# A change to a kernel

A Trainium2 kernel in Tile. Each change is traced through the code before it is run; then its result is given, and at the end why.

## The inputs

From the reference program:

~~~python
D_MODEL = 1024
BATCH = 1
SEQ = 1024
DEPTH = 1
FOX_HEADS = 8
FOX_HEAD_DIM = 128
FOX_WIDTH = FOX_HEADS * FOX_HEAD_DIM
FOX_BLOCK = 128
GDN_HEADS = 8
GDN_HEAD_K = 128
GDN_HEAD_V = 128
GDN_K_WIDTH = GDN_HEADS * GDN_HEAD_K
GDN_V_WIDTH = GDN_HEADS * GDN_HEAD_V
GDN_CONV = 4
GDN_CONV_CH = 2 * GDN_K_WIDTH + GDN_V_WIDTH
GDN_CHUNK = 64
D_FF = 2816
FFN_CONV = 3
EPS = 1e-6
IN_SIZES = (FOX_WIDTH, FOX_WIDTH, FOX_WIDTH, FOX_HEADS,
            GDN_K_WIDTH, GDN_K_WIDTH, GDN_V_WIDTH, GDN_HEADS, GDN_HEADS, GDN_V_WIDTH,
            D_MODEL, D_MODEL)
D_IN = sum(IN_SIZES)
kernel_name = "fox_gdn_parallel_hybrid_convffn"
_drawn_inputs = setup_inputs
def setup_inputs(seed: int = 0) -> dict:
    key = jax.random.key(seed)
    ks = jax.random.split(key, 20)
    L, D = DEPTH, D_MODEL
    nrm = jax.random.normal
    x = nrm(ks[0], (BATCH, SEQ, D), jnp.float32)
    norm_mix = 1.0 + 0.05 * nrm(ks[1], (L, D), jnp.float32)
    w_in = nrm(ks[2], (L, D, D_IN), jnp.float32) * D ** -0.5
    fox_f_bias = 3.0 + 0.5 * nrm(ks[3], (L, FOX_HEADS), jnp.float32)
    gdn_conv_w = nrm(ks[4], (L, GDN_CONV, GDN_CONV_CH), jnp.float32) * GDN_CONV ** -0.5
    gdn_a_log = jnp.log(jax.random.uniform(ks[5], (L, GDN_HEADS), jnp.float32, 1.0, 16.0))
    dt = jnp.exp(jax.random.uniform(ks[6], (L, GDN_HEADS), jnp.float32, math.log(1e-3), math.log(1e-1)))
    gdn_dt_bias = dt + jnp.log(-jnp.expm1(-dt))
    gdn_norm = 1.0 + 0.05 * nrm(ks[7], (L, GDN_HEAD_V), jnp.float32)
    w_branch_fox = nrm(ks[8], (L, FOX_WIDTH, D), jnp.float32) * FOX_WIDTH ** -0.5
    w_branch_gdn = nrm(ks[9], (L, GDN_V_WIDTH, D), jnp.float32) * GDN_V_WIDTH ** -0.5
    w_out = nrm(ks[10], (L, D, D), jnp.float32) * D ** -0.5
    norm_ffn = 1.0 + 0.05 * nrm(ks[11], (L, D), jnp.float32)
    w_up = nrm(ks[12], (L, D, 2 * D_FF), jnp.float32) * D ** -0.5
    ffn_conv_w = nrm(ks[13], (L, FFN_CONV, 2 * D_FF), jnp.float32) * FFN_CONV ** -0.5
    w_down = nrm(ks[14], (L, D_FF, D), jnp.float32) * D_FF ** -0.5
    norm_final = 1.0 + 0.05 * nrm(ks[15], (D,), jnp.float32)
    return {"x": x, "norm_mix": norm_mix, "w_in": w_in, "fox_f_bias": fox_f_bias,
            "gdn_conv_w": gdn_conv_w, "gdn_a_log": gdn_a_log, "gdn_dt_bias": gdn_dt_bias,
            "gdn_norm": gdn_norm, "w_branch_fox": w_branch_fox, "w_branch_gdn": w_branch_gdn,
            "w_out": w_out, "norm_ffn": norm_ffn, "w_up": w_up, "ffn_conv_w": ffn_conv_w,
            "w_down": w_down, "norm_final": norm_final}
def setup_inputs(seed=0):
    import zlib
    import numpy as np
    out = dict(_drawn_inputs(seed))
    spreads = {}
    factors = {'gdn_norm': 3.276}
    for name, (base, spread) in spreads.items():
        noise = np.random.default_rng([zlib.crc32(name.encode()), seed]).standard_normal(out[name].shape)
        drawn = base * np.exp(spread * noise) if base else spread * noise
        out[name] = __import__('jax').numpy.asarray(drawn.astype(out[name].dtype))
    for name, factor in factors.items():
        out[name] = (out[name] * factor).astype(out[name].dtype)
    return out
~~~

## The kernel

This version passes the check below. Parts that the changes do not touch are left out, as marked.

~~~python
from contextlib import ExitStack
import numpy as np
import concourse.bass as bass
import concourse.tile as tile
from concourse import mybir
from concourse.masks import make_identity
F32 = mybir.dt.float32
F32R = mybir.dt.float32r
AF = mybir.ActivationFunctionType
ALU = mybir.AluOpType
AX = mybir.AxisListType
PSUM = bass.MemoryType.PSUM
DRAM = bass.MemoryType.DRAM
P = 128
S = 1024
D = 1024
KD = D // P
NT = S // P
H = 8
NB = S // P
# ... lines 21 to 25 left out
VGW = 262
QSCALE = 128.0 ** -0.5
def take(gen, n):
    for _ in range(n):
        if next(gen, DONE) is DONE:
            return False
    return True
def run(gen):
    while True:
        try:
            next(gen)
        except StopIteration as e:
            return e.value
def finish(gen):
    for _ in gen:
        pass
DONE = object()
class Block:
    def __init__(self, tc, a, out, dbg=None):
        self.tc, self.nc, self.a, self.out, self.dbg = tc, tc.nc, a, out, dbg or {}
# ... lines 46 to 48 left out
    def split(self, hi, lo, src, lo_eng=None):
        nc = self.nc
        nc.scalar.copy(hi, src)
        (lo_eng or nc.vector).tensor_tensor(lo, src, hi.bitcast(F32), ALU.subtract)
    def operand(self, src, lo_eng=None):
        oh = self.wt.tile([P, 512], F32R, tag="oh", bufs=4, name="oh")
        ol = self.wt.tile([P, 512], F32R, tag="ol", bufs=4, name="ol")
        self.split(oh, ol, src, lo_eng or self.nc.gpsimd)
        return oh, ol
    def wload(self, src):
        wr = self.st.tile([P, 1024], F32, tag="wr", bufs=3, name="wr")
        self.nc.sync.dma_start(wr, src)
        return wr
# ... lines 62 to 70 stand in the diff
            for lhs, act, first, last in ((w_h, ah, True, False), (w_h, al, False, False), (w_l, ah, False, True)):
                for j in range(2):
                    sl = slice(j * 512, (j + 1) * 512)
                    nc.tensor.matmul(ps[:, sl], lhs, act[:, k, sl],
                                     start=(first and k == 0), stop=(last and k == KD - 1))
                    yield
        return ps
    def block_product(self, ps, w, b, first):
        (w_h, w_l), (b_h, b_l) = w, b
        for k in range(4):
            sl = slice(k * P, (k + 1) * P)
            for i, (lhs, rhs) in enumerate(((w_h, b_h), (w_h, b_l), (w_l, b_h))):
                self.nc.tensor.matmul(ps, lhs[:, sl], rhs[:, k, :], start=(first and k == 0 and i == 0),
# ... lines 84 to 87 left out
    def strassen_lead(self, jobs, blk):
        banks = [self.bank() for _ in range(2 * len(jobs))]
        lead = list(zip(banks, banks[len(jobs):]))
        for job, (b, a) in zip(jobs, lead):
            w1 = self.wload(job[0])
            yield from self.block_product(a, self.operand(w1[:, 0:512]), blk["11"], True)
            yield from self.block_product(b, self.operand(w1[:, 512:1024]), blk["21"], True)
        return lead
    def strassen(self, jobs, blk, lead=(), pace=1):
# ... lines 97 to 103 left out
        def operands(i, job):
            w1, w2 = self.wload(job[0]), self.wload(job[1])
            a11, a12, a21, a22 = w1[:, 0:512], w1[:, 512:1024], w2[:, 0:512], w2[:, 512:1024]
            if i >= len(lead):
                yield self.operand(a11)
                yield self.operand(a12)
            s1 = comb(a21, a22, ALU.add)
            s2 = comb(s1, a11, ALU.subtract)
            s3 = comb(a11, a21, ALU.subtract)
            s4 = comb(a12, s2, ALU.subtract)
            for t in (s3, s1, s2, a22, s4):
                yield self.operand(t)
        def lookahead(n):
            queue = []
            for i, job in enumerate(jobs):
                for o in operands(i, job):
                    queue.append(o)
                    if len(queue) > n:
                        yield queue.pop(0)
            yield from queue
        def temp(tag):
            return sx.tile([P, 512], F32, tag=tag, bufs=1, name=tag)
        left, right = slice(0, 512), slice(512, 1024)
        ops = lookahead(2)
        rest = []
        def advance():
            n = pace
            while n and rest:
# ... lines 132 to 135 left out
        for i, (_, _, done) in enumerate(jobs):
            c1 = sx.tile([P, S], F32, tag="c", bufs=self.nc_, name="c1")
            if i < len(lead):
                b, a = lead[i]
            else:
                b, a = bank(), bank()
                yield from product(a, next(ops), blk["11"], True)
# ... lines 143 to 145 left out
            if i >= len(lead):
                yield from product(b, next(ops), blk["21"], True)
            v.tensor_tensor(c1[:, left], b, p1, ALU.add)
            advance()
            d = bank()
            yield from product(d, next(ops), blk["t3"], True)
# ... lines 152 to 155 left out
            yield from product(c, next(ops), blk["t1"], True)
            advance()
            yield from product(a, next(ops), blk["t2"], False)
# ... lines 159 to 161 left out
            v.tensor_tensor(u5, c, u, ALU.add)
            c2 = sx.tile([P, S], F32, tag="c", bufs=self.nc_, name="c2")
            v.tensor_tensor(c2[:, right], p7, u5, ALU.add)
            advance()
            yield from product(d, next(ops), blk["t4"], False)
            v.tensor_tensor(c2[:, left], d, u, ALU.add)
            rest.append(done(1, c2))
            advance()
            e = bank()
            yield from product(e, next(ops), blk["22"], True)
            v.tensor_tensor(c1[:, right], e, u5, ALU.add)
            rest.append(done(0, c1))
            advance()
        for r in rest:
            finish(r)
    def blocks(self, pool, names):
        return {n: tuple(pool.tile([P, 4, 512], F32R, name=f"b{n}{x}") for x in "hl") for n in names}
    def block_sums(self, blk, x12, x22, sl, pool):
# ... lines 180 to 182 left out
        def put(n, t):
            self.split(blk[n][0][:, :, sl], blk[n][1][:, :, sl], t, g)
# ... lines 185 to 198 left out
        v.tensor_tensor(t4, t4, part("21", 1), ALU.add)
# ... lines 200 to 202 left out
    def rsqrt(self, out, x, mul, add):
        nc = self.nc
        nc.gpsimd.tensor_scalar(out, x, float(mul), float(add), op0=ALU.mult, op1=ALU.add)
# ... lines 206 to 209 left out
        elif n > 1:
            nh = nh.to_broadcast([out.shape[0], n])
        nc.gpsimd.tensor_tensor(out, out, nh, ALU.pow)
    def run(self):
        tc = self.tc
        def pool(stack, name, **kw):
            return stack.enter_context(tc.tile_pool(name=name, bufs=1, reuse_waits="tile", **kw))
        with ExitStack() as ctx:
            self.cp = ctx.enter_context(tc.tile_pool(name="const", bufs=1))
            self.dr = ctx.enter_context(tc.tile_pool(name="scratch", bufs=1, space=DRAM))
            self.constants()
            ctx.enter_context(tc.manual_schedule(engines={mybir.EngineType.PE}))
            psum, left, right = ExitStack(), ExitStack(), ExitStack()
            def banks(small, mm=0):
                psum.close()
# ... lines 225 to 227 left out
                    self.mm = pool(psum, "ps_mm", space=PSUM)
            banks(8)
            blk = self.blocks(pool(right, "hn", side="right"), ("11", "21", "22"))
            blk = self.head_in(blk, right)
            banks(3, 5)
            self.st = pool(right, "stream", side="right")
            self.wt = pool(right, "weights", side="right")
            self.sx = pool(right, "sums", side="right")
            self.nc_ = 2
            self.project(blk, lambda: pool(left, "fox_in"))
            right.close()
            banks(3)
# ... lines 240 to 256 stand in the diff
            self.sx = pool(left, "sums2")
            self.nc_ = 3
            self.ffn_up(pool(left, "up"), jobs, blk, lead)
            left.close()
            right.close()
            psum.close()
            self.mm = pool(psum, "ps_mm3", space=PSUM)
            self.ffn_down()
            psum.close()
    def constants(self):
        nc, a, cp = self.nc, self.a, self.cp
        self.ident = cp.tile([P, P], F32, name="ident")
# ... lines 269 to 278 left out
    def parameters(self):
        nc, a, cp = self.nc, self.a, self.cp
        def load(name, shape, src):
            t = cp.tile(shape, F32, name=name)
            nc.sync.dma_start(t, src)
            return t
        self.nm = load("nm", [P, KD], a["norm_mix"])
        yield
        self.nf = load("nf", [P, KD], a["norm_ffn"])
        self.cw = load("cw", [P, 24, 4], a["gdn_conv_w"])
        self.fw = load("fw", [P, 2 * KF, 3], a["ffn_conv_w"])
        self.fb = load("fb", [P, H], a["fox_f_bias"].partition_broadcast(P))
        self.al = load("al", [P, H], a["gdn_a_log"].partition_broadcast(P))
        self.db = load("db", [P, H], a["gdn_dt_bias"].partition_broadcast(P))
# ... lines 293 to 303 left out
    def head_in(self, blk, right):
        tc, nc, a = self.tc, self.nc, self.a
        self.vd = self.dr.tile([S, D], F32, name="vd")
        self.sm = self.cp.tile([P, NT, 24], F32, name="sm")
        with tc.tile_pool(name="hin", bufs=1) as pool, ExitStack() as px:
            xp = px.enter_context(tc.tile_pool(name="xin", bufs=1))
            blk = dict(blk, **self.blocks(pool, ("12",)))
            def part(k, t):
                hi, lo = blk[f"{k // 4 + 1}{t // 4 + 1}"]
                sl = slice(t % 4 * P, (t % 4 + 1) * P)
                return hi[:, k % 4, sl], lo[:, k % 4, sl]
            def wgroup(g, eng):
                wh = pool.tile([P, KD * VGW], F32R, tag="vwh", bufs=2, name="vwh")
                wl = pool.tile([P, KD * VGW], F32R, tag="vwl", bufs=2, name="vwl")
                for q in range(4):
                    sl = slice(q * 2 * VGW, (q + 1) * 2 * VGW)
                    wr = pool.tile([P, 2 * VGW], F32, tag="vwr", bufs=4, name="vwr")
                    nc.sync.dma_start(wr, a["w_tok"][g][:, sl])
                    self.split(wh[:, sl], wl[:, sl], wr, eng)
                return wh, wl
            def rows(g, t, wh, wl):
                ps = self.small()
                o = ps[:, 0:VGW]
                for k in range(KD):
# ... lines 328 to 331 left out
                    nc.tensor.matmul(o, lo, w_h, start=False, stop=(k == KD - 1))
# ... lines 333 to 340 left out
            def columns(xn, t):
                tsl = slice(t % 4 * P, (t % 4 + 1) * P)
                for g in range(2):
# ... lines 344 to 351 left out
                    self.split(hi[:, :, tsl], lo[:, :, tsl], tmp)
            def whole(n, sl):
                t = pool.tile([P, 4, P], F32, tag="tw", bufs=2, name="tw")
                hi, lo = blk[n]
                nc.gpsimd.tensor_tensor(t, hi[:, :, sl].bitcast(F32), lo[:, :, sl].bitcast(F32), ALU.add)
                return t
            for t in range(NT):
                xt = xp.tile([P, D], F32, tag="x", bufs=3, name="xt")
                nc.sync.dma_start(xt, a["x"][t * P:(t + 1) * P, :])
                if t == 0:
                    params = self.parameters()
                    take(params, 1)
# ... lines 364 to 366 left out
                elif t == 2:
                    finish(params)
# ... lines 369 to 372 left out
            px.close()
            blk.update(self.blocks(right.enter_context(tc.tile_pool(name="hnt", bufs=1, side="right", reuse_waits="tile")),
                                   ("t1", "t2", "t3", "t4")))
            scalars = self.scalars()
            for g in range(1, NVG):
                w = wgroup(g, nc.gpsimd)
                take(scalars, 1)
                for t in range(NT):
                    rows(g, t, *w)
                    if t % 4 == 2 and g < 3:
                        sl = slice((2 * (g - 1) + t // 4) * P, (2 * (g - 1) + t // 4 + 1) * P)
                        self.block_sums(blk, whole("12", sl), whole("22", sl), sl, pool)
        return {k: v for k, v in blk.items() if k != "12"}
    def scalars(self):
        tc, nc = self.tc, self.nc
        cp = self.cp
        def tl(name, h=H):
# ... lines 390 to 393 left out
        def bc(x, h=H):
            return x.unsqueeze(2).to_broadcast([P, h, NT])
        v = nc.vector
        self.gc, self.egc, self.ngc = tl("gc"), tl("egc"), tl("ngc")
        self.dkl, self.egl, self.beta = tl("dkl"), tl("egl"), tl("beta")
        self.rows_d = self.dr.tile([2 * H * NT, P], F32, name="rows")
        with tc.tile_pool(name="scal", bufs=1) as pool:
            def tw(name):
                return pool.tile([P, 2 * H, NT], F32, name=name)
            z, az, e, u, l, d = (tw(n) for n in ("z", "az", "e", "u", "l", "d"))
            v.tensor_tensor(z[:, 0:H], col(1), bc(self.db), ALU.add)
            v.scalar_tensor_tensor(z[:, H:], col(0), -1.0, bc(self.fb), op0=ALU.mult, op1=ALU.subtract)
            v.scalar_tensor_tensor(az, z, -1.0, z, op0=ALU.mult, op1=ALU.max)
            nc.scalar.activation(e, az, AF.Exp, scale=-1.0)
            v.tensor_scalar(u, e, 1.0, None, op0=ALU.add)
            nc.scalar.activation(l, u, AF.Ln)
            v.tensor_scalar(d, u, -1.0, None, op0=ALU.add)
# ... lines 411 to 413 left out
            v.tensor_tensor(l, l, d, ALU.add)
            v.scalar_tensor_tensor(l, z, 0.0, l, op0=ALU.max, op1=ALU.add)
            coef = pool.tile([P, 2 * H], F32, name="coef")
            nc.gpsimd.memset(coef, -1.0)
            nc.scalar.activation(coef[:, 0:H], self.al, AF.Exp)
            v.tensor_scalar(coef[:, 0:H], coef[:, 0:H], -1.0, None, op0=ALU.mult)
            g = tw("g")
            v.tensor_tensor(g, l, bc(coef, 2 * H), ALU.mult)
# ... lines 422 to 432 left out
            for t in range(1, NT):
                v.tensor_tensor(carry[:, :, t:t + 1], carry[:, :, t - 1:t], tot[:, H:, t - 1:t], ALU.add)
            rt = tw("rt")
            v.tensor_copy(rt[:, 0:H], cum[:, 0:H])
            v.scalar_tensor_tensor(rt[:, H:], cum[:, H:], -1.0, carry, op0=ALU.mult, op1=ALU.subtract)
            v.tensor_copy(self.gc, cum[:, 0:H])
            v.tensor_scalar(self.ngc, self.gc, -1.0, None, op0=ALU.mult)
            nc.scalar.activation(self.egc, self.gc, AF.Exp)
            v.tensor_tensor(self.dkl, tot[:, 0:H], self.gc, ALU.subtract)
            nc.scalar.activation(self.dkl, self.dkl, AF.Exp)
            nc.scalar.activation(self.egl, tot[:, 0:H], AF.Exp)
            nc.scalar.activation(self.beta, col(2), AF.Exp, scale=-1.0)
            v.tensor_scalar(self.beta, self.beta, 1.0, None, op0=ALU.add)
# ... lines 446 to 454 left out
    def row(self, pool, i, tag, bufs, tiles=slice(0, NT)):
# ... lines 456 to 459 left out
    def project(self, blk, fox_pool):
        tc, nc, a = self.tc, self.nc, self.a
        dr, cp = self.dr, self.cp
        def spill(name, n=H):
            return [dr.tile([P, S], F32, name=f"{name}{h}") for h in range(n)]
# ... lines 465 to 467 left out
        self.gt_d = spill("gtd", 2 * KD)
        rk, self.rq, self.brk, self.brk2, self.kbn = (
            cp.tile([P, H, NB], F32, name=n) for n in ("rk", "rq", "brk", "brk2", "kbn"))
        gs = ExitStack()
        pool = gs.enter_context(tc.tile_pool(name="gin", bufs=1, reuse_waits="tile"))
        halves = (slice(0, 512), slice(512, 1024))
        def tanh_half(src, sl, pool, tag):
            th = pool.tile([P, 512], F32, tag=tag, bufs=2 if tag == "th" else 4, name="th")
            nc.scalar.activation(th, src[:, sl], AF.Tanh, scale=0.5)
            return th
        def conv(i, h):
            def gen(_, c):
                w = self.cw[:, i * H + h]
                r = pool.tile([P, S], F32, tag="r", bufs=4, name="r")
                nc.scalar.activation(r, c, AF.Copy, scale=w[:, 3:4])
                yield
                for s in (1, 2, 3):
                    nc.vector.scalar_tensor_tensor(r[:, s:], c[:, :S - s], w[:, 3 - s:4 - s], r[:, s:],
                                                   op0=ALU.mult, op1=ALU.add)
# ... lines 487 to 489 left out
                for t, sl in zip(th, halves):
                    nc.vector.scalar_tensor_tensor(r[:, sl], t, 1.0, r[:, sl], op0=ALU.add, op1=ALU.mult)
                tiles[i, h] = r
                if all((j, h) in tiles for j in range(3)):
                    queue.append(products(h))
# ... lines 495 to 500 left out
        def gate(e):
            def gen(_, c):
                nc.scalar.activation(c, c, AF.Tanh, scale=0.5)
                nc.sync.dma_start(self.gt_d[e], c)
                yield
            return gen
        def gz(h):
            def gen(_, c):
                th = [tanh_half(c, sl, self.sx, "ws") for sl in halves]
                yield
                for t, sl in zip(th, halves):
                    nc.vector.scalar_tensor_tensor(c[:, sl], t, 1.0, c[:, sl], op0=ALU.add, op1=ALU.mult)
                nc.sync.dma_start(self.gz_d[h], c)
            return gen
        def products(h):
            qT, kT, vT = (tiles.pop((i, h)) for i in range(3))
            nc.sync.dma_start(self.kT_d[h], kT)
            gr = [self.row(pool, h, "gr", 2, slice(4 * g, 4 * g + 4)) for g in range(2)]
            def tok(src, g, dst, ssum):
                ps = self.small()
                for j in range(4):
                    n = 4 * g + j
                    nc.tensor.transpose(ps[:, j * P:(j + 1) * P], src[:, n * P:(n + 1) * P], self.ident)
# ... lines 524 to 527 left out
                if ssum is not None:
                    sq = pool.tile([P, P], F32, tag="sq", bufs=1, name="sq")
                    for j in range(4):
                        sl = slice(j * P, (j + 1) * P)
# ... lines 532 to 544 left out
            def inner(src, dst):
                for g in range(2):
                    ps = self.small()
                    for j in range(4):
                        sl = slice((4 * g + j) * P, (4 * g + j + 1) * P)
                        nc.tensor.matmul(ps[:, j * P:(j + 1) * P], kT[:, sl], src[:, sl], start=True, stop=True)
# ... lines 551 to 568 left out
            yield from inner(qT, self.aq_d)
# ... lines 570 to 573 left out
            yield from inner(kT, self.at_d)
            self.rsqrt(rk[:, h], sums[1], 1.0, 4 * EPS)
        def factors():
            v = nc.vector
            v.tensor_scalar(self.rq, self.rq, QSCALE, None, op0=ALU.mult)
            v.tensor_tensor(self.brk, self.beta, rk, ALU.mult)
            v.tensor_tensor(self.brk2, self.brk, rk, ALU.mult)
            v.scalar_tensor_tensor(self.kbn, self.brk2, -1.0, self.egc, op0=ALU.mult, op1=ALU.mult)
            v.tensor_scalar(self.brk, self.brk, 0.5, None, op0=ALU.mult)
        tiles, queue = {}, []
        chunks = [(a["w_gdn"][i * H + h], conv(i, h)) for h in range(H) for i in range(3)]
        for h in range(H):
            chunks += [(a["w_fox"][h], spilled(self.q_d[h])), (a["w_fox"][H + h], spilled(self.k_d[h]))]
        chunks += [(a["w_gate"][e], gate(e)) for e in range(2 * KD)]
        chunks += [(a["w_gz"][h], gz(h)) for h in range(H)]
        jobs = [(w1, w2, lambda i, c, d=(d1, d2): d[i](i, c))
                for (w1, d1), (w2, d2) in zip(chunks[::2], chunks[1::2])]
        heads, wait, inv, fox, left = 0, 36, None, None, len(jobs) * 84
        with ExitStack() as ix:
            for i, _ in enumerate(self.strassen(jobs, blk, pace=3)):
                left -= 1
                if heads < H:
                    if not queue:
                        wait = 36
                    elif wait:
                        wait -= 1
                    elif next(queue[0], DONE) is DONE:
# ... lines 601 to 605 left out
                elif inv is None:
                    gs.close()
                    factors()
                    inv = self.inverse(ix.enter_context(tc.tile_pool(name="inv", bufs=1, reuse_waits="tile")))
                elif fox is None:
                    if i % 20 == 19 and not take(inv, 1):
                        ix.close()
                        fox = self.fox_first(fox_pool())
                elif left < 130 and left % 20 == 0:
                    take(fox, 1)
            finish(fox)
# ... lines 617 to 623 left out
    def inverse(self, ip):
        tc, nc, dr = self.tc, self.nc, self.dr
        Q = 64
        nt = ip.tile([P, Q, Q], F32, name="invn")
        y = ip.tile([P, Q, Q], F32, name="invy")
        br = ip.tile([P, Q], F32, name="invb")
# ... lines 630 to 633 left out
        self.brh = self.cp.tile([Q, H, NB], F32, name="brh")
        yield
        ps = self.small()
# ... lines 637 to 643 left out
        for s in range(2):
            nc.sync.dma_start(br[s * Q:(s + 1) * Q, :], self.br_d[:, s * Q:(s + 1) * Q])
            for h in range(H):
                src = self.at_d[h].rearrange("m (n c) -> n m c", n=NB)
                nc.sync.dma_start(nt[s * Q + h * NB:s * Q + (h + 1) * NB, :, :],
                                  src[:, s * Q:(s + 1) * Q, s * Q:(s + 1) * Q])
# ... lines 650 to 652 left out
        for r in range(4):
            yield
            sl = slice(16 * r, 16 * r + 16)
            nc.vector.tensor_tensor(nt[:, sl], nt[:, sl], br.unsqueeze(1).to_broadcast([P, 16, Q]), ALU.mult)
        yield
        for m in range(Q - 1):
            n, w = m + 1, Q - 1 - m
            cuts = (0, n) if n * w <= 512 else (0, n // 2, n)
            for i0, i1 in zip(cuts, cuts[1:]):
# ... lines 662 to 666 left out
                nc.vector.tensor_tensor(y[:, i0:i1, n:Q], y[:, i0:i1, n:Q], tv, ALU.add)
            yield
        nc.sync.dma_start(self.y_d, y)
        for r in range(4):
            sl = slice(16 * r, 16 * r + 16)
# ... lines 672 to 675 left out
    def fox_load(self, dst, src):
        self.nc.sync.dma_start(dst.bitcast(F32), src)
# ... lines 678 to 683 left out
    def fox_key(self):
        self.split(self.kh, self.kl, self.kl.bitcast(F32), self.nc.gpsimd)
    def fox_values(self):
        raw = self.vl.bitcast(F32)
        self.nc.gpsimd.tensor_copy(self.vf, raw[:, 3::4, :])
        self.split(self.vh, self.vl, raw, self.nc.gpsimd)
    def fox_bias(self, h):
        nc = self.nc
        nc.sync.dma_start(self.cr, self.rows_d[(H + h) * NT:(H + h + 1) * NT, :].rearrange("t c -> (t c)")
# ... lines 693 to 697 left out
    def fox_first(self, pool):
        self.qh, self.ql, self.kh, self.kl = (pool.tile([P, S], F32R, name=n) for n in ("qh", "ql", "kh", "kl"))
        self.cr, self.cd = (pool.tile([P, S], F32, name=n) for n in ("cr", "cd"))
        self.vh, self.vl = (pool.tile([P, NT, P], F32R, name=n) for n in ("vh", "vl"))
        self.vf = pool.tile([P, 2, P], F32, name="vf")
        self.fox_load(self.ql, self.q_d[0])
        self.fox_load(self.kl, self.k_d[0])
        self.fox_bias(0)
        self.fox_load_values(0)
        yield
        self.fox_query()
        yield
        self.fox_key()
        yield
        self.fox_values()
    def fox(self, pool):
        nc, a = self.nc, self.a
# ... lines 715 to 721 stand in the diff
                p = pool.tile([P, n], F32, tag=f"p{t}", name=f"p{t}")
                mx = pool.tile([P, 4], F32, tag="mx", bufs=4, name="mx")
                top = NEG
                for lo in range(0, n, w):
                    sp = self.small()
                    sl = slice(lo, lo + max(w, 2 * P))
                    o = sp[:, 0:sl.stop - lo]
                    nc.tensor.matmul(o, qh[:, tsl], kh[:, sl], start=True, stop=False)
                    nc.tensor.matmul(o, qh[:, tsl], kl[:, sl], start=False, stop=False)
                    nc.tensor.matmul(o, ql[:, tsl], kh[:, sl], start=False, stop=True)
                    for c0, c1, src in ((lo, min(lo + w, t * P), cr), (max(lo, t * P), lo + w, cd)):
                        if c0 >= c1:
                            continue
                        i = (c0 > lo) + 2 * (lo > 0)
                        nc.vector.tensor_tensor_reduce(p[:, c0:c1], sp[:, c0 - lo:c1 - lo], src[:, c0:c1], 1.0, top,
                                                       ALU.add, ALU.max, mx[:, i:i + 1])
                        top = mx[:, i:i + 1]
                    yield
                mm = pool.tile([P, 2], F32, tag="mm", bufs=4, name="mm")
# ... lines 741 to 747 stand in the diff
                pts.append(p)
            def attend(h, half, pts):
                yps = self.ms.tile([P, 512], F32, tag="ya", bufs=1, name="ya")
                last = 4 * half + 3
                queue = []
                def product():
                    j, off, ops = queue.pop(0)
                    for i, (v, p) in enumerate(ops):
                        nc.tensor.matmul(yps[:, off:], v, p[:, off:] if j < last else p,
                                         start=(j == 0 and i == 0), stop=(j == last))
                for j in range(last + 1):
                    t0 = max(j, 4 * half)
                    off = (t0 - 4 * half) * P
                    tp = self.small()
                    for t in range(t0, last + 1):
                        o = (t - 4 * half) * P
                        nc.tensor.transpose(tp[:, o:o + P], pts[t][:, j * P:(j + 1) * P], self.ident)
                    if j < last:
                        ph = pool.tile([P, 512], F32R, tag="ph", bufs=3, name="ph")
                        pl = pool.tile([P, 512], F32R, tag="pl", bufs=3, name="pl")
                        self.split(ph[:, off:], pl[:, off:], tp[:, off:])
                        queue.append((j, off, ((vh[:, j, :], ph), (vh[:, j, :], pl), (vl[:, j, :], ph))))
                    else:
                        pf = pool.tile([P, P], F32, tag="pf", bufs=2, name="pf")
                        nc.scalar.copy(pf, tp[:, off:])
                        queue.append((j, off, ((vf[:, half, :], pf),)))
                    if j >= 2:
                        product()
                    yield
                product()
                yield
                product()
                ye = pool.tile([P, 512], F32, tag="ye", bufs=1, name="ye")
                nc.scalar.copy(ye, yps)
                nc.sync.dma_start(self.yf_d[h][:, half * 512:(half + 1) * 512], ye)
# ... lines 783 to 789 stand in the diff
                    for i, _ in enumerate(attend(h, half, pts)):
                        if h + 1 < H and half == 0:
                            if i == 0:
                                self.fox_load(ql, self.q_d[h + 1])
                                self.fox_load(kl, self.k_d[h + 1])
                                self.fox_bias(h + 1)
                        elif h + 1 < H:
                            if i == 0:
                                self.fox_query()
                            elif i == 3:
                                self.fox_key()
# ... lines 801 to 807 stand in the diff
        if True:
            def view(t):
                return t.rearrange("p (n c) -> p n c", n=NB)
            def prep(h):
                def ld(tag, src, bufs=3):
                    t = pool.tile([P, NB, P], F32, tag=tag, bufs=bufs, name=tag)
                    nc.sync.dma_start(t, view(src))
                    return t
                at = pool.tile([Q, NB, Q], F32, tag="sat", bufs=1, name="sat")
                nc.sync.dma_start(at, view(self.at_d[h])[0:Q, :, Q:P])
                x11 = pool.tile([Q, NB, Q], F32, tag="sx1", bufs=1, name="sx1")
                nc.sync.dma_start(x11, self.x_d[h * NB:(h + 1) * NB].rearrange("n m j -> m n j"))
                x22 = pool.tile([Q, NB, Q], F32, tag="sx2", bufs=1, name="sx2")
                y22 = self.y_d[Q + h * NB:Q + (h + 1) * NB].rearrange("n i c -> i n c")
                nc.sync.dma_start(x22, y22)
                xt = pool.tile([P, NB, P], F32, tag="sxt", bufs=3, name="sxt")
                nc.gpsimd.memset(xt[Q:P, :, 0:Q], 0.0)
                nc.sync.dma_start(xt[0:Q, :, 0:Q], self.y_d[h * NB:(h + 1) * NB].rearrange("n i c -> i n c"))
                nc.sync.dma_start(xt[Q:P, :, Q:P], y22)
                kt = ld("skt", self.kt_d[h])
                kT = ld("skT", self.kT_d[h])
                vb = ld("svt", self.vt_d[h])
                aq = ld("saq", self.aq_d[h])
# ... lines 831 to 838 stand in the diff
                    nc.tensor.matmul(ps[0:Q, n * Q:(n + 1) * Q], at[:, n, :], x11[:, n, :], start=True, stop=True)
                u1 = pool.tile([Q, NB, Q], F32, tag="su1", bufs=1, name="su1")
                nc.vector.tensor_tensor(u1, ps[0:Q].rearrange("p (n c) -> p n c", n=NB), bc(self.brh, Q), ALU.mult)
                yield
                ps = self.small()
                for n in range(NB):
                    nc.tensor.matmul(ps[0:Q, n * Q:(n + 1) * Q], u1[:, n, :], x22[:, n, :], start=True, stop=True)
                nc.vector.tensor_scalar(xt[0:Q, :, Q:P], ps[0:Q].rearrange("p (n c) -> p n c", n=NB), -1.0, None,
                                        op0=ALU.mult)
                ready[h] = (xt, kt, kT, vb, aq, qd)
                yield
            def scan(h):
                xt, kt, kT, vb, aq, qd = ready.pop(h)
                o = self.so.tile([P, NB, P], F32, tag="so", bufs=3, name="so")
                sumo = self.so.tile([P, NB], F32, tag="sumo", bufs=3, name="sumo")
                st = None
                for n in range(NB):
                    us = self.ms.tile([P, 512], F32, tag="us", bufs=2, name="us")
                    r = vb[:, n, :]
                    if n:
                        nc.tensor.matmul(us[:, 0:P], kT[:, n, :], st, start=True, stop=True)
                        r = pool.tile([P, P], F32, tag="sr", bufs=4, name="sr")
                        nc.vector.scalar_tensor_tensor(r, us[:, 0:P], self.kbn[:, h, n:n + 1], vb[:, n, :],
                                                       op0=ALU.mult, op1=ALU.add)
# ... lines 863 to 867 left out
                    if n:
                        nc.tensor.matmul(op[:, 0:P], qd[:, n, :], st, start=True, stop=False)
                    yield
                    if n < NB - 1:
                        nc.tensor.matmul(us[:, 2 * P:3 * P], kt[:, n, :], u, start=True, stop=True)
                        s2 = pool.tile([P, P], F32, tag="ss", bufs=6, name="ss")
                        if n:
                            nc.vector.scalar_tensor_tensor(s2, st, self.egl[:, h, n:n + 1], us[:, 2 * P:3 * P],
                                                           op0=ALU.mult, op1=ALU.add)
                        else:
                            nc.vector.tensor_copy(s2, us[:, 2 * P:3 * P])
                        st = s2
# ... lines 880 to 885 left out
            def columns(h):
                o, sumo = outs.pop(h)
                gz = self.so.tile([P, S], F32, tag="sgz", bufs=1, name="sgz")
# ... lines 889 to 891 left out
                rs = self.so.tile([P, NB], F32, tag="srs", bufs=2, name="srs")
# ... lines 893 to 898 left out
                for g in range(2):
                    ps = self.small()
                    for j in range(4):
                        nc.tensor.transpose(ps[:, j * P:(j + 1) * P], o[:, 4 * g + j, :], self.ident)
                    y = self.so.tile([P, 512], F32, tag="yge", bufs=2, name="yge")
                    sl = slice(g * 512, (g + 1) * 512)
                    nc.vector.scalar_tensor_tensor(y, ps, self.gn[:, 0:1], gz[:, sl], op0=ALU.mult, op1=ALU.mult)
                    nc.sync.dma_start(self.yg_d[h][:, sl], y)
                    yield
            outs, ready, preps = {}, {}, {}
            def stream(s):
                prev = iter(())
# ... lines 911 to 920 stand in the diff
                    finish(prev)
                    prev = columns(h)
# ... lines 923 to 980 stand in the diff
            tsl = slice(i * P, (i + 1) * P)
            for lhs, part, first, last in ((yh, 0, True, False), (yh, 1, False, False), (yl, 0, False, True)):
                for j in range(2):
                    nc.tensor.matmul(o[j], lhs[:, tsl], w[j][part],
                                     start=(first and k == 0), stop=(last and k == nk - 1))
            yield
    def mix_out(self, blk, z0, t_pool):
        tc, nc, a = self.tc, self.nc, self.a
        self.h_d = [self.dr.tile([P, D], F32, name=f"hd{t}") for t in range(NT)]
        halves = (slice(0, 512), slice(512, 1024))
        with tc.tile_pool(name="mo", bufs=1, side="right", reuse_waits="tile") as pool:
            def products(t0, n, ps):
                for k in range(KD):
                    w = self.wsplit(a["w_out"][k], nc.vector)
                    yh = pool.tile([P, 3 * P], F32R, tag="yh", bufs=2, name="yh")
                    yl = pool.tile([P, 3 * P], F32R, tag="yl", bufs=2, name="yl")
                    for c0, c1, src in ((t0, min(t0 + n, 4), self.z[0]), (max(t0, 4), t0 + n, self.z[1])):
                        if c0 < c1:
                            sl, zl = slice((c0 - t0) * P, (c1 - t0) * P), slice(c0 % 4 * P, (c0 % 4 + c1 - c0) * P)
                            self.split(yh[:, sl], yl[:, sl], src[k][:, zl])
                    yield from self.rows_product(ps, k, KD, w, yh, yl)
# ... lines 1002 to 1014 left out
            def rows(t, ps, ht):
                for j, sl in enumerate(halves):
                    nc.vector.scalar_tensor_tensor(ht[:, sl], ps[j], 0.5, ht[:, sl], op0=ALU.mult, op1=ALU.add)
                nc.sync.dma_start(self.h_d[t], ht)
                xn = self.norm_rows(ht, pool, "h")
                tsl = slice(t % 4 * P, (t % 4 + 1) * P)
                def put(n, tmp):
                    self.split(blk[n][0][:, :, tsl], blk[n][1][:, :, tsl], tmp)
                def steps():
# ... lines 1024 to 1033 left out
                return steps()
            rest = []
            for t0, n in ((0, 3), (3, 3), (6, 2)):
# ... lines 1037 to 1042 left out
                for r in rest:
                    finish(r)
                if t0 == 3:
                    z0.close()
# ... lines 1047 to 1049 left out
            first = self.strassen_lead(jobs[:2], blk)
            take(first, 16)
            for r in rest:
                take(r, 1)
                take(first, 8)
                finish(r)
            lead = run(first)
            return jobs, lead
    def ffn_up(self, pool, jobs, blk, lead):
# ... lines 1059 to 1061 left out
        def done(f):
            acc = {}
            def conv(i, c):
                w = fw[:, 2 * f + i]
                t = acc[i] = pool.tile([P, S], F32, tag="fa", bufs=4, name="fa")
                nc.scalar.activation(t, c, AF.Copy, scale=w[:, 2:3])
                yield
                for s in (1, 2):
                    nc.vector.scalar_tensor_tensor(t[:, s:], c[:, :S - s], w[:, 2 - s:3 - s], t[:, s:],
                                                   op0=ALU.mult, op1=ALU.add)
# ... lines 1072 to 1078 left out
        finish(self.strassen([(*job, done(f)) for f, job in enumerate(jobs)], blk, lead))
    def ffn_down(self):
        tc, nc, a = self.tc, self.nc, self.a
        with tc.tile_pool(name="down", bufs=1, reuse_waits="tile") as pool:
            nfin = pool.tile([P, D], F32, name="nfin")
            nc.scalar.dma_start(nfin, a["norm_final"].partition_broadcast(P))
            for t0 in (0, 4):
                ps = [[self.mm.tile([P, 512], F32, tag="mm", bufs=8, name="mm") for _ in range(2)] for _ in range(4)]
                for k in range(KF):
                    w = self.wsplit(a["w_down"][k])
# ... lines 1089 to 1092 left out
                    self.split(yh, yl, hr)
                    finish(self.rows_product(ps, k, KF, w, yh, yl))
                for i in range(4):
# ... lines 1096 to 1098 left out
                    for j in range(2):
                        sl = slice(j * 512, (j + 1) * 512)
                        nc.vector.tensor_tensor(ht[:, sl], ps[i][j], ht[:, sl], ALU.add)
# ... lines 1102 to 1109 left out
def layout(inputs):
    a = {k: np.asarray(v) for k, v in inputs.items()}
    cut = np.cumsum([0, D, D, D, H, D, D, D, H, H, D, D, D])
# ... lines 1113 to 1121 left out
    r = {
        "x": a["x"][0],
        "w_tok": tok.reshape(KD, P, NVG, VGW).transpose(2, 1, 0, 3).reshape(NVG, P, KD * VGW),
# ... lines 1125 to 1128 left out
        "w_branch": np.concatenate([chunks(a["w_branch_fox"][0]), chunks(a["w_branch_gdn"][0])]),
        "w_out": a["w_out"][0].reshape(KD, P, D),
        "w_up": up.reshape(2, KF, P, D).transpose(1, 0, 2, 3).reshape(2 * KF, P, D),
        "w_down": a["w_down"][0].reshape(KF, P, D),
        "norm_mix": per(a["norm_mix"][0], KD),
        "norm_ffn": per(a["norm_ffn"][0], KD),
# ... lines 1135 to 1143 left out
def kernel(**inputs):
    import concourse.bacc as bacc
    from concourse.bass_utils import run_bass_kernel_spmd
# ... lines 1147 to 1151 left out
    out = nc.dram_tensor("out_0_dram", (S, D), F32, kind="ExternalOutput").ap()
    with tile.TileContext(nc) as tc:
        Block(tc, aps, out).run()
    r = run_bass_kernel_spmd(nc, [arrays], core_ids=[0])
    return r.results[0]["out_0_dram"].reshape(1, S, D)
~~~

## The check

Each version is built for the chip and then run in the instruction-level simulator with its race detector on. The run must end, and the outputs must be finite and agree with the reference within bounds. A version can fail by a data race, a semaphore race, a deadlock, NaN or inf, wrong values, a read of memory that it has not written, or a refusal by the build. The simulator fills memory that was never written with NaN and refuses most reads of bytes that still belong to an earlier tile. Tile gives a tile its slot at its first write; tiles of one tag take their slots in the order in which the code first writes them, while other ready work may be reordered; a deadlock over slots is found when the kernel is built.

## Change 1, to the kernel above

~~~diff
--- before.py
+++ after.py
@@ -62,9 +62,9 @@
     def wsplit(self, src, lo_eng=None):
         wr = self.wload(src)
         return [self.operand(wr[:, 512 * i:512 * (i + 1)], lo_eng) for i in range(2)]
-    def dense(self, src, ah, al):
+    def dense(self, src, ah, al, w=None):
         nc = self.nc
-        w = self.wsplit(src)
+        w = w or self.wsplit(src)
         ps = self.mm.tile([P, 1024], F32, tag="mm2", bufs=self.nmm, name="mm")
         for k in range(KD):
             w_h, w_l = (t[:, (k % 4) * P:(k % 4 + 1) * P] for t in w[k // 4])
@@ -240,17 +240,21 @@
             self.st = pool(ctx, "stream2", side="right")
             so, sc = ExitStack(), ExitStack()
             self.so = pool(so, "so", side="right")
-            self.mix(pool(left, "fox"), pool(sc, "scan", side="right"))
+            zs, bs = ExitStack(), ExitStack()
+            self.z = []
+            def merge_pools():
+                left.close()
+                self.wt = pool(ctx, "weights2")
+                for half, stack in ((1, left), (0, zs)):
+                    zp = pool(stack, f"z{half}")
+                    self.z.insert(0, [zp.tile([P, 512], F32, name=f"z{half}{e}") for e in range(KD)])
+                self.merge_first(pool(bs, "br0"))
+            self.mix(pool(left, "fox"), pool(sc, "scan", side="right"), merge_pools)
             sc.close()
-            left.close()
-            self.wt = pool(ctx, "weights2")
             banks(4, 2)
-            self.z = []
-            for half in (1, 0):
-                zs = ExitStack() if half == 0 else left
-                zp = pool(zs, f"z{half}")
-                self.z.insert(0, [zp.tile([P, 512], F32, name=f"z{half}{e}") for e in range(KD)])
+            self.br.append(pool(bs, "br1"))
             self.merge(so)
+            bs.close()
             banks(2, 6)
             blk = self.blocks(pool(right, "hn2", side="right"), ("11", "21", "22"))
             jobs, lead = self.mix_out(blk, zs, lambda: pool(left, "hn2t"))
@@ -715,7 +719,7 @@
         if True:
             qh, ql, kh, kl, cr, cd, vh, vl, vf = (
                 self.qh, self.ql, self.kh, self.kl, self.cr, self.cd, self.vh, self.vl, self.vf)
-            def probs(t, pts):
+            def probs(h, t, pts):
                 n = (t + 1) * P
                 tsl = slice(t * P, n)
                 w = n if t < 4 else n // 2
@@ -741,7 +745,7 @@
                 nc.vector.tensor_scalar(mm[:, 0:1], top, -1.0, None, op0=ALU.mult)
                 nc.scalar.activation(p, p, AF.Exp, bias=mm[:, 0:1], accum_out=mm[:, 1:2])
                 nc.vector.reciprocal(mm[:, 1:2], mm[:, 1:2])
-                if t < 4:
+                if t < 4 or h == 0:
                     nc.scalar.activation(p, p, AF.Copy, scale=mm[:, 1:2])
                 else:
                     nc.gpsimd.tensor_tensor(p, p, mm[:, 1:2].to_broadcast([P, n]), ALU.mult)
@@ -783,7 +787,7 @@
             for h in range(H):
                 pts = []
                 for t in range(NT):
-                    yield from probs(t, pts)
+                    yield from probs(h, t, pts)
                     if t == 3 and h:
                         self.fox_values()
                 for half in range(2):
@@ -801,7 +805,7 @@
                         yield
                 if h + 1 < H:
                     self.fox_load_values(h + 1)
-    def mix(self, fp, pool):
+    def mix(self, fp, pool, before_last):
         tc, nc, a = self.tc, self.nc, self.a
         Q = 64
         self.yf_d, self.yg_d = ([self.dr.tile([P, S], F32, name=f"{n}{h}") for h in range(H)] for n in ("yfd", "ygd"))
@@ -831,8 +835,9 @@
                 qd = ld("sqd", self.qd_d[h])
                 def bc(x, n=P):
                     return x[:, h, :].unsqueeze(2).to_broadcast([x.shape[0], NB, n])
-                nc.gpsimd.tensor_tensor(vb, vb, bc(self.brk), ALU.mult)
-                nc.gpsimd.tensor_tensor(kt, kt, bc(self.dkl), ALU.mult)
+                eng = nc.gpsimd if h > 1 else nc.vector
+                eng.tensor_tensor(vb, vb, bc(self.brk), ALU.mult)
+                eng.tensor_tensor(kt, kt, bc(self.dkl), ALU.mult)
                 yield
                 ps = self.small()
                 for n in range(NB):
@@ -911,10 +916,10 @@
                 for h in range(s, H, 2):
                     finish(preps.pop(h))
                     for i, _ in enumerate(scan(h)):
-                        if i in (2, 9, 12):
+                        if i in (1, 6, 8):
                             take(prev, 1)
-                        if h + 2 < H and i in (13, 18, 21):
-                            if i == 13:
+                        if h + 2 < H and i in (14, 18, 21):
+                            if i == 14:
                                 preps[h + 2] = prep(h + 2)
                             take(preps[h + 2], 1)
                         yield
@@ -923,58 +928,66 @@
                 self.last.append(prev)
             self.last = []
             fox = self.fox(fp)
-            streams = [stream(0), stream(1)]
-            i = 0
-            while take(fox, 1):
+            streams, steps = [stream(0), stream(1)], [0, 0]
+            first = (12, 36)
+            for i in range(26 * H):
+                take(fox, 1)
                 if i in (0, 16):
                     preps[i // 16] = prep(i // 16)
                     take(preps[i // 16], 1)
-                if 10 <= i < 34:
-                    take(streams[0], i % 2)
-                elif i >= 34:
-                    take(streams[i % 2], 1)
-                i += 1
+                for s in range(2):
+                    due = (i + 1 - first[s]) * 93 // (26 * H - first[s])
+                    while steps[s] < due:
+                        take(streams[s], 1)
+                        steps[s] += 1
+            finish(fox)
+            before_last()
             for s in streams:
                 finish(s)
             for c in self.last:
                 take(c, 1)
+    def branch_operands(self, br):
+        nc, parts = self.nc, {}
+        def get(k):
+            if k not in parts:
+                r = self.st.tile([P, S], F32, tag="wr", bufs=3, name="yr")
+                nc.sync.dma_start(r, (self.yf_d, self.yg_d)[br][k])
+                i = int((KD * br + k) % 9 >= 4)
+                parts[k] = tuple(self.br[i].tile([P, S], F32R, tag=n, bufs=4 + i, name=n) for n in ("bh", "bl"))
+                self.split(*parts[k], r)
+            return parts[k]
+        class Part:
+            def __init__(self, i):
+                self.i = i
+            def __getitem__(self, key):
+                return get(key[1])[self.i][:, key[2]]
+        return Part(0), Part(1)
+    def merge_first(self, pool):
+        self.br = [pool]
+        self.br_weights = self.wsplit(self.a["w_branch"][0])
+        self.br_parts = self.branch_operands(0)
+        for k in range(4):
+            self.br_parts[0][:, k, :]
     def merge(self, so):
-        tc, nc, a = self.tc, self.nc, self.a
-        with tc.tile_pool(name="br", bufs=1, reuse_waits="tile") as pool:
-            def operands(br):
-                parts = {}
-                def get(k):
-                    if k not in parts:
-                        r = self.st.tile([P, S], F32, tag="wr", bufs=3, name="yr")
-                        nc.sync.dma_start(r, (self.yf_d, self.yg_d)[br][k])
-                        parts[k] = tuple(pool.tile([P, S], F32R, tag=n, bufs=KD + 1, name=n) for n in ("bh", "bl"))
-                        self.split(*parts[k], r)
-                    return parts[k]
-                class Part:
-                    def __init__(self, i):
-                        self.i = i
-                    def __getitem__(self, key):
-                        return get(key[1])[self.i][:, key[2]]
-                return Part(0), Part(1)
-            for br in range(2):
-                bh, bl = operands(br)
-                for e in range(KD):
-                    g = pool.tile([P, S], F32, tag="g", bufs=2, name="g")
-                    nc.sync.dma_start(g, self.gt_d[8 * br + e])
-                    ps = run(self.dense(a["w_branch"][8 * br + e], bh, bl))
-                    if self.last:
-                        for c in self.last:
-                            finish(c)
-                        self.last = None
-                        so.close()
-                    for j in range(2):
-                        z, sl = self.z[j][e], slice(j * 512, (j + 1) * 512)
-                        if br == 0:
-                            nc.vector.scalar_tensor_tensor(z, g[:, sl], 1.0, ps[:, sl], op0=ALU.add, op1=ALU.mult)
-                        else:
-                            nc.vector.scalar_tensor_tensor(g[:, sl], g[:, sl], 1.0, ps[:, sl],
-                                                           op0=ALU.add, op1=ALU.mult)
-                            nc.gpsimd.tensor_tensor(z, z, g[:, sl], ALU.add)
+        nc, a, pool = self.nc, self.a, self.br[1]
+        for br in range(2):
+            bh, bl = self.branch_operands(br) if br else self.br_parts
+            for e in range(KD):
+                g = pool.tile([P, S], F32, tag="g", bufs=2, name="g")
+                nc.sync.dma_start(g, self.gt_d[8 * br + e])
+                ps = run(self.dense(a["w_branch"][8 * br + e], bh, bl, None if br or e else self.br_weights))
+                if self.last:
+                    for c in self.last:
+                        finish(c)
+                    self.last = None
+                    so.close()
+                for j in range(2):
+                    z, sl = self.z[j][e], slice(j * 512, (j + 1) * 512)
+                    if br == 0:
+                        nc.vector.scalar_tensor_tensor(z, g[:, sl], 1.0, ps[:, sl], op0=ALU.add, op1=ALU.mult)
+                    else:
+                        nc.vector.scalar_tensor_tensor(g[:, sl], g[:, sl], 1.0, ps[:, sl], op0=ALU.add, op1=ALU.mult)
+                        nc.gpsimd.tensor_tensor(z, z, g[:, sl], ALU.add)
     def rows_product(self, ps, k, nk, w, yh, yl):
         nc = self.nc
         for i, o in enumerate(ps):
~~~

### Trace

1. The hunks, in order.
 - `dense` takes optional split weights `w`.
 - `run` moves `left.close()`, `weights2`, the z pools and a new `br0` pool into `merge_pools`, run inside `mix`. `br1` opens after `sc.close()`.
 - `probs` takes `h`, and head 0 scales on ScalarE for every t.
 - `prep` uses VectorE for heads 0 and 1.
 - `stream` moves the `columns` takes from scan steps 2, 9, 12 to 1, 6, 8, and the first `prep` take from 13 to 14.
 - The driver loop now paces the two streams by `due`.
 - `merge` is split; tags `bh`/`bl` get 4 slots in `br0` and 5 in `br1`.

2. `w = w or self.wsplit(src)`: `br_weights` is a non-empty list, so it is truthy and used once, at br=0, e=0. The later fifteen calls split their own. The `oh`/`ol` tags have 4 slots and each `wsplit` takes 2, as before. Closed.

3. Pool order on the left: `left.close()` drops `fox` and `fox_in` after `finish(fox)`, and the scan uses neither. Then come `weights2`, z1, z0, br0 and later br1. `bs.close()` removes br1 then br0, before `zs` closes in `mix_out`. LIFO holds.

4. Space during the tail of `mix`. Left: weights2 16384, z 32768, br0 32768, together 81920 bytes. Right: stream2 12288, `so` about 20640, scan about 87040 printed. The sum is 201888, plus printed constants of about 5.4 KiB, against about 212,800. Some tiles of scan and constants are left out, so the total cannot be formed; the printed part fits.

5. Do the branch slots turn over? br=0 k=0..3 take br0, and k=4..7 take br1. For br=1, k=0 gives 8%9=8, the fifth br1 slot; k=1..4 give 0..3 and reuse br0; k=5..7 give 4..6 and reuse the first br1 slots. Each reused tile was last read by br=0, e=7 matmuls, earlier on TensorE. `merge_first` touches only k=0..3, before `self.br` has a second entry. Its reads of `yf_d[0..3]` follow `finish(fox)`. Closed.

6. Engine legality: `tensor_tensor` on VectorE with SBUF operands and a broadcast is legal, and so is `activation` Copy with a [P,1] scale.

7. Pacing. A fox head yields 12 times in `probs` and 5+9 in `attend`, 26 in all, so 26*H = 208 loop passes. Stream 0 reaches step n at i = 11 + ceil(196n/93), stream 1 at i = 35 + ceil(172n/93). Both reach 93 at i=207, so the lag, 11 steps at i=35, shrinks to zero. The old loop kept it at 12. Four scans of 23 yields plus an end give 93, which fits; the scan yields are partly left out.

8. Does a `prep` slot (3 per tag) block? prep(3), stream 1 step 15, i=63; scan(0) ends at stream 0 step 24, i=62. prep(5) is emitted at i=106, before scan(2) ends at i=111, but its first take has no matmul, and its second take is at i=113. prep(7) is at i=148; its second take (i=156) uses only `at`, `x11` and `u1`, which have their own tags, and the third, which writes `xt`, is at i=161, after scan(4) ends at i=159. No TensorE instruction waits on a later one. Closed.

9. Does `so` (3 slots) block? scan(3) starts at i=80; `columns(0)` gets its third take at stream 0 step 32, i=79. Closed. scan(5) starts at i=122, and `columns(2)` gets its third take at step 55, i=127. In between only the n=0 output of scan(5) waits, so it holds one PSUM tile `op`.

10. scan(7) starts at stream 1 step 70, i=165. Its `o` needs a slot while o(4), o(5) and o(6) are live. `columns(4)` gets takes at stream 0 steps 71, 76 and 78, i = 161, 172 and 176. If the g=1 transposes of o(4) fall in the third take, o(7) has no slot until i=176.

11. What does TensorE, manually scheduled in code order, meet before i=176? By i=175 stream 1 has done step 75, scan steps 0..5, which is n=0 and n=1 of scan(7) on either reading of the hidden yields. Both `op` results must be evacuated into o(7), so two `op` tiles stay held.

12. Meanwhile scan(6) on stream 0 reaches its n=2 `op` at scan step 6 or 7 (i=172 or 174), before the third take at scan step 8 of the same stream. That is a third `op` tile ahead of the transposes.

13. How many `op` tiles exist? The Trainium skill's PSUM page gives 8 banks of 2 KiB per partition. `banks(3)` gives three one-bank `small` tiles, `ya` takes 1 and `us` takes 2, leaving at most two for `op` if it has its own tag. The `op` allocation line and the evacuation are left out. With two, the third `op` waits for scan(7)'s evacuation, which waits for o(4), which waits for transposes queued behind that third `op`: a cycle on TensorE order.

14. The old pacing closed this: with a lag of 12, scan(3) began only after stream 0's scan step 12, where the third `columns` take stood, and the same held for every later head.

15. `sgz` has one slot: `columns(5)` transposes g=0 at stream 1 step 76, i=176, after stream 0's step 78 in the same pass. That closes.

16. Weighing: the branch rotation, pool order and prep slots close on printed lines. The shrinking lag leaves o(7) waiting on transposes that TensorE meets later than a third `op`. This would be found as a slot deadlock while building. It rests on the hidden `op` buffer count and the place of the yield in `columns`; if either is more generous, the version passes. The forecast leans to the deadlock, with real doubt.

Verdict before the run: it deadlocks (chance of passing: 48 in 100).

### Result

The version deadlocked.

~~~text
DeadlockException: Deadlock detected!
Tile yr_11661 (needed by I-11662, InstDMACopy from kernel.py::954) is waiting for a slot of tag 'wr' of pool 'stream2' (bufs=3); all of that tag's slots are held by wr_11639, yr_11649, yr_11655.
Tile sgz_10960 (needed by I-10961, InstDMACopy from kernel.py::894) is waiting for a slot of tag 'sgz' (without tag= or offset=, a tile's tag is its name) of pool 'so' (bufs=1); all of that tag's slots are held by sgz_10848.
Tile so_10921 (needed by I-10957, InstTensorCopy from kernel.py::886) is waiting for a slot of tag 'so' (without tag= or offset=, a tile's tag is its name) of pool 'so' (bufs=3); all of that tag's slots are held by so_10104, so_10809, so_9901.
Tile op_11034 (needed by I-11035, InstMatmult from kernel.py::874) is waiting for a slot of tag 'op' (without tag= or offset=, a tile's tag is its name) of pool 'ps_ms' (bufs=2); all of that tag's slots are held by op_10927, op_11026.
If the tiles on a line above must be live at the same time, raise bufs= for their tag or give some of them another tag.
  line 1166, in kernel: with tile.TileContext(nc) as tc:
~~~

## Trying a fix

Steps 9 to 14 found this fault. The message bears them out: so_10921, likely `o` of scan(7), waits on three held `so` tiles. The 2 slots of `op` are held by op_10927 and op_11026, so op_11034 blocks TensorE. Pacing both streams at stream 0's rate restores the lag at no SBUF cost.

~~~diff
--- before.py
+++ after.py
@@ -937,5 +937,5 @@
                     take(preps[i // 16], 1)
                 for s in range(2):
-                    due = (i + 1 - first[s]) * 93 // (26 * H - first[s])
+                    due = (i + 1 - first[s]) * 93 // (26 * H - first[0])
                     while steps[s] < due:
                         take(streams[s], 1)
~~~

The lag stays at 11 or 12 steps. With 23 yields per scan, each third `columns` take comes about 7 passes before the next scan start that needs its `so` slot, in both directions. Stream 1 stands at step 81 when fox ends, so 12 steps of scan(7) follow `before_last()`; `merge_first` adds no TensorE work ahead of them. No space is added. The main risk is a hidden fault in the split branch pools. Chance of passing: 84 in 100.

The patched version passed the check.

The run confirms that a steady lead of 11 or 12 steps removes the slot cycle; it does not test the branch pools alone, and the patched version was not run on a chip. The patch cures the fault for the check. It gives up finishing stream 1 with fox: 12 steps follow `before_last()`. A fourth `so` slot is another place, at 4096 bytes per partition; it was not run, and left-out tiles keep its fit from being shown. The trip counts rest on left-out yields.

## Why change 1 failed

The deciding rule joins the code and the message: TensorE follows code order under `manual_schedule`, so transposes that free a slot must precede any matmul that waits for that slot's next tile. Before the change, alternating takes held the lead at 12 steps, so each odd scan from scan(3) on started after the third `columns` take that it depends on. Separate divisors for the two streams removed that guarantee.

On a chip. The build stops while the instructions are being ordered, so no program exists and nothing reaches a chip.

The trace in hindsight. Steps 10 to 13 decided it and hold: recounted, scan(7) starts at i=165, the third `columns(4)` take is at i=176, and scan(6)'s third `op` is at i=172 or 174. The space sum of 201888, the 26 yields per head, the branch slot rotation and the prep counts also recount.

Step 13 inferred at most two `op` tiles from the eight banks, and the message confirms that count. Steps 10 to 12 rested on left-out yields and evacuation lines, which the message and the passing run of the patched version bear out without printing them. Step 15 closed `sgz` as a fault of its own; its wait in the message is likely a consequence. Step 14 is false where it says that the same held for every later head. Under the old loop scan(4) starts at stream 0 step 47, i=102, and the third `columns(1)` take is at stream 1 step 36, i=105. By then scan(4) has not reached n=1, so at most its n=0 output waits, as in step 9, and TensorE goes on. The 48 reflected doubt about those hidden lines only.

To carry over. When a change alters the relative pace of interleaved generators that share slots under a fixed TensorE order, compute their lead at the last trips as well as the first, and check that the TensorE instructions that must run before a slot is released come ahead, in code order, of any TensorE instruction that waits, directly or through other engines, for that slot's next tile.
